# A change to a kernel

A Trainium2 kernel in raw Bass. Each change is traced through the code before it is run; then its result is given, and at the end why.

## The inputs

From the reference program:

~~~python
D_MODEL = 1024
BATCH = 1
SEQ = 512
DEPTH = 1
GRID_W = 64
CTX_LEN = 256
D_CONV = 512
CONV_W = 3
D_RWKV = 512
HEAD_SIZE = 64
N_RWKV_HEADS = D_RWKV // HEAD_SIZE
D_MIX = D_CONV + D_RWKV
D_DECAY_LORA = 64
D_AAA_LORA = 64
D_GATE_LORA = 128
COL_SIZES = (D_CONV, D_CONV, D_CONV, D_RWKV, D_RWKV, D_RWKV, D_GATE_LORA, D_DECAY_LORA, D_DECAY_LORA, D_AAA_LORA, D_AAA_LORA)
COL_SPLITS = (512, 1024, 1536, 2048, 2560, 3072, 3200, 3264, 3328, 3392)
D_IN_PROJ = 3 * D_CONV + 3 * D_RWKV + D_GATE_LORA + 2 * D_DECAY_LORA + 2 * D_AAA_LORA
N_KEYS = 128
N_EXPERTS = N_KEYS * N_KEYS
PEER_HEADS = 8
PEER_TOPK = 16
D_QUERY = 256
D_HALF = D_QUERY // 2
PEER_CHUNK = 128
NORM_EPS = 1e-6
LNX_EPS = 64e-5
kernel_name = 'hybrid_conv_rwkv7_peer_dit_layer'
_drawn_inputs = setup_inputs
def setup_inputs(seed: int = 0) -> dict:
    key = jax.random.key(seed)
    ks = jax.random.split(key, 25)
    L, D = DEPTH, D_MODEL
    def nrm(k, shape, s):
        return jax.random.normal(k, shape, jnp.float32) * s
    return {
        'x': nrm(ks[0], (BATCH, SEQ, D), 1.0),
        'c': nrm(ks[1], (BATCH, D), 1.0),
        'ctx': nrm(ks[2], (BATCH, CTX_LEN, D), 1.0),
        'c_ctx': nrm(ks[3], (D,), 1.0),
        'w_mod': nrm(ks[4], (L, D, 6 * D), 0.5 * D ** -0.5),
        'b_mod': nrm(ks[5], (L, 6 * D), 0.01),
        'norm_gains': 1.0 + nrm(ks[6], (L, 4, D), 0.05),
        'w_in': nrm(ks[7], (L, D, D_IN_PROJ), D ** -0.5),
        'w_out': nrm(ks[8], (L, D_MIX, D), D_MIX ** -0.5),
        'conv_w': nrm(ks[9], (L, CONV_W, D_CONV), CONV_W ** -0.5),
        'tshift_mu': jax.random.uniform(ks[10], (L, 2, 3, D_RWKV), jnp.float32, 0.0, 0.5),
        'decay_w0': jax.random.uniform(ks[11], (L, 2, D_RWKV), jnp.float32, -6.0, 0.0),
        'decay_w2': nrm(ks[12], (L, 2, D_DECAY_LORA, D_RWKV), 0.5 * D_DECAY_LORA ** -0.5),
        'iclr_a0': nrm(ks[13], (L, 2, D_RWKV), 0.5),
        'iclr_a2': nrm(ks[14], (L, 2, D_AAA_LORA, D_RWKV), 0.5 * D_AAA_LORA ** -0.5),
        'gate_w2': nrm(ks[15], (L, D_GATE_LORA, D_RWKV), D_GATE_LORA ** -0.5),
        'k_k': 0.85 + nrm(ks[16], (L, D_RWKV), 0.05),
        'k_a': 1.0 + nrm(ks[17], (L, D_RWKV), 0.05),
        'r_k': nrm(ks[18], (L, N_RWKV_HEADS, HEAD_SIZE), 0.1),
        'lnx_g': 1.0 + nrm(ks[19], (L, D_RWKV), 0.05),
        'lnx_b': nrm(ks[20], (L, D_RWKV), 0.01),
        'peer_wq': nrm(ks[21], (L, D, PEER_HEADS * D_QUERY), D ** -0.5),
        'peer_subkeys': nrm(ks[22], (L, PEER_HEADS, 2, N_KEYS, D_HALF), D_HALF ** -0.5),
        'peer_u': nrm(ks[23], (L, N_EXPERTS, D), D ** -0.5),
        'peer_v': nrm(ks[24], (L, N_EXPERTS, D), D ** -0.5),
    }
def setup_inputs(seed=0):
    import zlib
    import numpy as np
    out = dict(_drawn_inputs(seed))
    spreads = {}
    factors = {'lnx_b': 5.396}
    for name, (base, spread) in spreads.items():
        noise = np.random.default_rng([zlib.crc32(name.encode()), seed]).standard_normal(out[name].shape)
        drawn = base * np.exp(spread * noise) if base else spread * noise
        out[name] = __import__('jax').numpy.asarray(drawn.astype(out[name].dtype))
    for name, factor in factors.items():
        out[name] = (out[name] * factor).astype(out[name].dtype)
    return out
~~~

## The kernel

This version passes the check below. Parts that the changes do not touch are left out, as marked.

~~~python
import concourse.bass as bass
from concourse import mybir
from contextlib import ExitStack
F32 = mybir.dt.float32
U32 = mybir.dt.uint32
ALU = mybir.AluOpType
ACT = mybir.ActivationFunctionType
AX = mybir.AxisListType
P = 128
D = 1024
KT = D // P
T = 512
TC = 256
TT = T + TC
NT = T // P
NTC = TC // P
GRID = 64
DH = 64
PAIRS = 4
# ... lines 20 to 23 left out
MOD_SLABS = [(0, 256), (256, 512), (768, 512), (1280, 512), (1792, 256)]
# ... lines 25 to 29 left out
TOPK = 16
# ... lines 31 to 33 left out
NCAND = sum(m * w for _, m, w in ROWS)
(MP_R, MP_K, MP_V, MN_R, MN_K, MN_V, W0_F, W0_B, A0_F, A0_B, K_K, K_A, R_K, LNX_G, LNX_B,
 CV0, CV1, CV2) = range(18)
NPAR = 18
# ... lines 38 to 50 left out
def _layer(nc, stack, x, c, ctx_in, c_ctx, w_mod, b_mod, norm_gains, w_in, w_out, conv_w, tshift_mu,
# ... lines 52 to 56 left out
    psum_all = stack.enter_context(nc.psum_tensor("banks", [P, 8 * 512], F32))
    psum = [psum_all[:, 512 * i:512 * i + 512] for i in range(8)]
    class Cut:
        def __init__(self, at, end=ARENA):
            self.at, self.end = at, end
        def __call__(self, *shape):
# ... lines 63 to 70 left out
            elif len(shape) == 3:
                a = a.rearrange("p (a b c) -> p a b c", b=shape[1], c=shape[2])
            elif len(shape) == 4:
# ... lines 74 to 78 left out
    ident = keep(P)
    xn = keep(NT, D)
    head_ones = keep(P)
    mix_diag = keep(P)
    par = keep(PAIRS + 1, NPAR)
# ... lines 84 to 95 left out
    ctxn = cut(NTC, D)
    wm = [cut(KT, w) for _, w in MOD_SLABS[:-1]]
    modrow = cut(2 * D)
    prow = cut(P)
    prow2 = cut(P)
    xs = cut(NTC + NT, D)
    pcolA = cut(P)
# ... lines 103 to 112 left out
    wm.append(cut(KT, MOD_SLABS[-1][1]))
# ... lines 114 to 159 left out
    QQ = [cut(2, NB * P) for _ in range(2)]
# ... lines 161 to 164 left out
    LE0, LO0, SV0 = (cut(2, NB * P) for _ in range(3))
    IK0 = cut(2, NB, P)
    LE1, LO1, SV1 = (cut(2, NB * P) for _ in range(3))
# ... lines 168 to 172 left out
    LE2, LO2, SV2 = (cut(2, NB * P) for _ in range(3))
# ... lines 174 to 270 left out
    latents_loaded = [sem(f"latents_loaded{i}") for i in range(NT)]
    context_loaded = [sem(f"context_loaded{i}") for i in range(NTC)]
    wmod_loaded = [sem(f"wmod_loaded{i}") for i in range(len(MOD_SLABS))]
    constants_made = sem("constants_made")
    silu_made = sem("silu_made")
    part_pick_made = sem("part_pick_made")
    params_transposed = sem("params_transposed")
    param_columns_made = sem("param_columns_made")
    mod_products = sem("mod_products")
    mod_rows_moved = sem("mod_rows_moved")
# ... lines 281 to 284 left out
    normed_rows = sem("normed_rows")
    rows_transposed = sem("rows_transposed")
# ... lines 287 to 377 left out
    expert_weights = sem("expert_weights")
    weight_diagonals = sem("weight_diagonals")
    experts_added = sem("experts_added")
    h2_current = sem("h2_current")
    final_scalar = sem("final_scalar")
    final_vector = sem("final_vector")
    output_stored = sem("output_stored")
    passed = sem("waits_passed")
    block = stack.enter_context(nc.Block())
    x_v = x[0].rearrange("(t p) d -> t p d", p=P)
    ctx_v = ctx_in[0].rearrange("(t p) d -> t p d", p=P)
    wmod_v = w_mod[0].rearrange("(p k) n -> p k n", k=KT)
    win_v = w_in[0].rearrange("(k p) n -> p k n", p=P)
    def credit(engine, semaphore, n):
        engine.sem_inc(semaphore, n)
    def apart(engine):
        engine.sem_inc(passed, 1)
    W1, W2 = [psum[0], psum[2]], [psum[1], psum[3]]
    C1, C2 = psum[4], psum[5]
    B = [psum[6], psum[7]]
    ORDER = [[0, 1, 2], [0, 2, 1]]
    ITEMS = [[0, 1, 2, 3], [3, 2, 1, 0]]
    FP = {"g": 1, "nT": 2, "bkT": 3, "vT": 4}
    FS = {"m": 1, "bk": 2, "v": 3}
    FV = {"ge": 1, "go": 2}
    BP = {"a0": 1, "z0": 2, "a1": 3, "t0": 4, "x1": 5, "q": 6}
    BS = {"x0": 1, "q": 2}
    BV = {"a0": 1, "z0": 2, "a1": 3, "x1": 4}
    NFP, NFS, NFV, NBP, NBS, NBV = (len(t) for t in (FP, FS, FV, BP, BS, BV))
    SUB_STEPS = 2 * (SUB - 2) + 2
    NBLK = 3 * PAIRS
    def bcast(m, rows, cols):
        w = cols.stop - cols.start
        return m[rows, cols].unsqueeze(1).broadcast_to([rows.stop - rows.start, NB, w])
# ... lines 412 to 418 stand in the diff
            do(m, m + 2 if m + 2 < NBLK else None, m - 1 if m else None)
        tail()
    def head_step(g, k):
        return 6 * g + k + (1 if g >= 3 else 0)
    def head_rows(g):
        if g < 3:
            return ysum[:, g], ysum[:, 3]
        x = [slice(0, 2), slice(2, NXC)][g - 3]
        return ysum[:, 3, x], head_squares[:, x]
    def head_stats(g, i):
        n = [NXC, NXC, NXC, 2, NXC - 2][g]
        return gn_stats[:, 16 * g + 8 * i:16 * g + 8 * i + n]
    def spread_stats(g, i):
        a = head_stats(g, i)
        return a.unsqueeze(2).broadcast_to([P, a.shape[1], DH])
    def sum_heads(dve, g):
        y, _ = head_rows(g)
        nc.vector.tensor_reduce(head_stats(g, 0), y, AX.X, ALU.add).then_inc(head_norm_vector, 1)
        dve.wait_ge(head_norm_vector, head_step(g, 1))
        nc.vector.tensor_scalar(head_stats(g, 0), head_stats(g, 0), 1.0 / DH, None, ALU.mult).then_inc(head_norm_vector, 1)
    def center_heads(dve, g):
        y, _ = head_rows(g)
        dve.wait_ge(head_norm_vector, head_step(g, 2))
        nc.vector.tensor_tensor(y, y, spread_stats(g, 0), ALU.subtract).then_inc(head_norm_vector, 1)
    def square_heads(act, g):
        y, squares = head_rows(g)
        act.wait_ge(head_norm_vector, head_step(g, 3))
        nc.scalar.activation(squares, y, ACT.Square).then_inc(head_norm_scalar, 1)
    def sum_squares(dve, g):
        _, squares = head_rows(g)
        dve.wait_ge(head_norm_scalar, 2 * g + 1)
        nc.vector.tensor_reduce(head_stats(g, 1), squares, AX.X, ALU.add).then_inc(head_norm_vector, 1)
    def root_heads(act, g):
        act.wait_ge(head_norm_vector, head_step(g, 4))
        nc.scalar.activation(head_stats(g, 1), head_stats(g, 1), ACT.Sqrt, bias=eps[:, 2:3], scale=1.0 / DH).then_inc(head_norm_scalar, 1)
    def scale_heads(dve, g):
        y, _ = head_rows(g)
# ... lines 456 to 478 left out
    def sync4(sp, conv_load):
# ... lines 480 to 532 left out
        def do(m, nxt, chain):
# ... lines 534 to 548 left out
            if m == NBLK - 2:
                for d in range(2):
                    sp.wait_ge(front_products[d], NFP * NBLK)
                for t in range(NT):
# ... lines 553 to 630 left out
    def pool4(pool):
# ... lines 632 to 635 left out
        def identities(k):
            for rows in (LOW, HIGH):
                placed[0] += 1
                nc.gpsimd.tensor_copy(IK[k][rows, :, :, rows], ident[rows, rows].unsqueeze(1).unsqueeze(1).broadcast_to(
                    [DH, 2, NB, DH])).then_inc(identities_placed, 1)
                pool.wait_ge(identities_placed, placed[0])
        S = slice(0, 8 * 2 * NB)
# ... lines 643 to 703 left out
    def scalar4(act, conv_copy):
        def copies(mm, i, which):
# ... lines 706 to 715 left out
            elif (cb, i) == (2, 3):
# ... lines 717 to 813 left out
    def vector4(dve, conv_rows):
# ... lines 815 to 879 left out
        def do(m, nxt, chain):
# ... lines 881 to 912 left out
            elif 0 < p < PAIRS - 1 and b == 2:
# ... lines 914 to 930 left out
    def tensor4(pe, conv_product):
# ... lines 932 to 979 left out
        def turn_pair(p, nxt):
            pe.wait_ge(head_norm_vector, head_step(p, 6))
            pe.wait_ge(front_scalar[0], NFS * NBLK if nxt is None else NFS * nxt + FS["bk"])
            for t in range(4):
                m = nc.tensor.transpose(W2[0][:, P * t:P * t + P], two_chunks(p, t), ident)
# ... lines 985 to 995 left out
        def head_turns(bank, left, s):
            four(lambda i: by_head(lambda rows: bank[rows, DH * i:DH * i + DH], lambda rows: left[rows, i],
                                   lambda rows: ident[rows, rows]), s)
# ... lines 999 to 1012 left out
        def turn_inputs(m, d):
            four(lambda i: nc.tensor.transpose(W2[d][:, P * i:P * i + P], BKs[m % 2][:, d, i], ident), front_products[d])
            pe.wait_ge(values_loaded[d], 16 * m + 16)
            pe.wait_ge(front_scalar[d], NFS * m + FS["m"])
            four(lambda i: nc.tensor.transpose(W1[d][:, P * i:P * i + P], VSs[:, d, i], ident), front_products[d])
# ... lines 1018 to 1113 left out
    def sync5(sp):
# ... lines 1115 to 1140 left out
        sp.wait_ge(mixer_output, NT)
# ... lines 1142 to 1186 left out
    def square_rows(act, t):
        act.wait_ge(norm1_vector, 4 * t + 3)
        nc.scalar.activation(norm_row(t), xn[:, t, :], ACT.Square, accum_out=stats5[:, 4 * t + 2:4 * t + 3]).then_inc(norm1_scalar, 1)
        act.wait_ge(norm1_scalar, 4 * t + 3)
        nc.scalar.activation(stats5[:, 4 * t + 3:4 * t + 4], stats5[:, 4 * t + 2:4 * t + 3], ACT.Sqrt, bias=eps[:, 0:1],
                             scale=1.0 / D).then_inc(norm1_scalar, 1)
# ... lines 1193 to 1229 left out
    def scalar5(act):
# ... lines 1231 to 1249 left out
        square_rows(act, 0)
# ... lines 1251 to 1257 left out
        move_tiles(PAIRS - 1, slice(1, NT), psum[1][:, 0:3 * P]).then_inc(y_moved, 1)
# ... lines 1259 to 1297 left out
    def turn_rows(pe, t):
        for h in range(2):
            if t == 0:
                pe.wait_ge(h2_rows, 2 * h + 2)
            for k in range(4):
                m = nc.tensor.transpose(psum[h][:, P * k:P * k + P], norm_row(t)[:, P * (4 * h + k):P * (4 * h + k) + P], ident)
# ... lines 1304 to 1307 left out
    def tensor5(pe):
        def subkeys(b):
            if b == 2:
                pe.wait_ge(subkeys_moved, 1)
            elif b == 3:
                pe.wait_ge(y_moved, 2 * PAIRS)
            for i in range(4):
                m = nc.tensor.transpose(psum[SUBKEY_BANKS[b]][:, P * i:P * i + P], skn[:, 4 * b + i], ident)
            m.then_inc(subkeys_transposed, 1)
        def queries(h):
# ... lines 1318 to 1321 left out
            elif h == 1:
                pe.wait_ge(wq_low, 48)
            elif h == 4:
# ... lines 1325 to 1343 left out
        nc.tensor.transpose(psum[4][:, 0:P], two_chunks(PAIRS - 1, 0), ident).then_inc(y_transposed, 1)
# ... lines 1345 to 1362 left out
        for t in range(1, NT):
            m = nc.tensor.transpose(psum[1][:, P * (t - 1):P * t], two_chunks(PAIRS - 1, t), ident)
# ... lines 1365 to 1379 left out
    NSL = TOPK
    FROM_SBUF = 3
    V_LAG = 4
    LAST_HEAD = NT * HEADS - 1
# ... lines 1384 to 1386 left out
    PRODUCTS = NSL * LAST_HEAD + len(MULTIPLIED)
# ... lines 1388 to 1393 left out
    def tiles6(engine, body, tail):
        for t in range(NT):
# ... lines 1396 to 1402 left out
    def sync6(sp):
        for t in range(NT - 1):
            sp.wait_ge(final_vector, 4 * t + 8)
            sp.dma_start(out_v[t], out_tile).then_inc(output_stored, 16)
        for h in range(2):
            sp.wait_ge(final_vector, 4 * (NT - 1) + 7 + 2 * h)
            sp.dma_start(out_v[NT - 1][:, 512 * h:512 * h + 512], out_tile[:, 512 * h:512 * h + 512]).then_inc(output_stored, 16)
        sp.wait_ge(output_stored, 16 * NT + 32)
    def pool6(pool):
        def gather(kind, g, hi, j, first):
            ring, table, sems, used = [(u_ring, peer_u[0], u_rows, dots), (v_ring, peer_v[0], v_rows, experts_added)][kind]
            if not (first and hi == 0 and j < RING):
                pool.wait_ge(used, NSL * g + j + 1 - RING)
# ... lines 1416 to 1418 left out
        def body(t, first):
            for h in range(HEADS):
# ... lines 1421 to 1425 left out
                for j in range(NSL):
                    if first and (h, j) == (0, NSL // 2):
# ... lines 1428 to 1431 left out
                    if first and h == 0:
# ... lines 1433 to 1436 left out
                        if j == NSL - 1:
# ... lines 1438 to 1440 left out
                    elif first and h == 1:
                        if j >= RING + V_LAG:
                            gather(1, 0, 0, j - V_LAG, True)
                    elif j >= V_LAG:
                        gather(1, g - 1, (h - 1) % HEADS, j - V_LAG, False)
                    else:
                        gather(1, g - 2, (h - 2) % HEADS, NSL - V_LAG + j, False)
        def tail():
            for j in range(NSL - V_LAG, NSL):
                gather(1, LAST_HEAD - 1, HEADS - 2, j, False)
            for j in LAST_ROWS:
# ... lines 1452 to 1454 left out
                pool.wait_ge(dots, NSL * LAST_HEAD + j + 1)
                row, landed, _ = last_row(j)
# ... lines 1457 to 1460 left out
    def scalar6(act):
        def diags(g, hp, js):
            for j in js:
                if not (isinstance(g, int) and g == 0 and j < 4):
                    act.wait_ge(experts_added, NSL * g + j - 3)
                nc.scalar.activation(diag[:, j % 4], ident, ACT.Identity, scale=expert_w[:, hp % 2, j:j + 1]).then_inc(weight_diagonals, 1)
        def last_diagonals():
            act.wait_ge(expert_weights, LAST_HEAD + 1)
            for k, j in enumerate(MULTIPLIED):
                act.wait_ge(experts_added, NSL * LAST_HEAD + k - 3)
                nc.scalar.activation(diag[:, k % 4], ident, ACT.Identity,
                                     scale=expert_w[:, LAST_HEAD % 2, j:j + 1]).then_inc(weight_diagonals, 1)
        def finish_last():
            t = NT - 1
            nc.scalar.activation(final_stats[:, 5:6], eps[:, 0:1], ACT.Sqrt)
            act.wait_ge(experts_added, PRODUCTS + 1)
            nc.scalar.activation(tail_squares, psum_all[:, 6 * 512:8 * 512], ACT.Square, accum_out=final_stats[:, 0:1]).then_inc(final_scalar, 1)
            act.wait_ge(final_scalar, 4 * t + 1)
            nc.scalar.activation(final_stats[:, 3:4], final_stats[:, 0:1], ACT.Sqrt, bias=eps[:, 0:1], scale=1.0 / D).then_inc(final_scalar, 1)
        def exps(g):
            act.wait_ge(experts_chosen, g + 1)
            act.wait_ge(probabilities, 2 * g)
            nc.scalar.activation(prob, top[:, g % 2], ACT.Exp, bias=neg_largest[:, g % 2:g % 2 + 1],
                                 accum_out=exp_sum[:, 0:1]).then_inc(probabilities_raised, 1)
        def take_outputs(t):
            act.wait_ge(experts_added, NSL * HEADS * (t + 1))
            act.wait_ge(output_stored, 16 * t + 16)
            nc.scalar.activation(out_tile, psum_all[:, 6 * 512:8 * 512], ACT.Identity).then_inc(final_scalar, 1)
            act.wait_ge(final_scalar, 4 * t + 1)
            act.wait_ge(final_vector, 4 * t + 4)
            for h in range(2):
                i = nc.scalar.activation(square_dump[:, 0:512], out_tile[:, 512 * h:512 * h + 512], ACT.Square,
                                         accum_out=final_stats[:, h:h + 1])
                i.then_inc(final_scalar, 1)
                if h == 0:
                    act.wait_ge(final_scalar, 4 * t + 2)
        def root_of_squares(t):
            act.wait_ge(final_vector, 4 * t + 5)
            nc.scalar.activation(final_stats[:, 3:4], final_stats[:, 2:3], ACT.Sqrt, bias=eps[:, 0:1], scale=1.0 / D).then_inc(final_scalar, 1)
        def late_query(i):
            act.wait_ge(late_queries, i + 1)
            nc.scalar.activation(qB[:, i % 2], LATE_QUERY_BANKS[i % 2][:, 0:3 * P], ACT.Identity).then_inc(late_queries_moved, 1)
        def late_scores(i):
            act.wait_ge(late_scores_done, i + 1)
            nc.scalar.activation(SC[:, 1:NT, i, :], v3(LATE_SCORE_BANKS[i % 2][:, 0:3 * P]), ACT.Identity).then_inc(late_scores_moved, 1)
        def body(t, first):
            for h in range(HEADS):
                g = t * HEADS + h
                late = late_head(t, h)
                if first and h == 1:
                    square_rows(act, 1)
                    act.wait_ge(expert_weights, 1)
                    diags(0, 0, range(4))
                    square_outputs(act, 2, 0)
                    diags(0, 0, range(4, 8))
                    square_rows(act, 2)
                    diags(0, 0, range(8, 12))
                    square_outputs(act, 3, 0)
                elif first and h == 2:
                    square_rows(act, 3)
                    move_columns(act, 1)
                    move_columns(act, 2)
                    act.wait_ge(expert_weights, 2)
                    diags(1, 1, range(12))
                    move_columns(act, 3)
                elif late is not None:
                    act.wait_ge(expert_weights, g)
                    diags(g - 1, (h - 1) % HEADS, range(4))
                    late_query(2 * late)
                    diags(g - 1, (h - 1) % HEADS, range(4, 9))
                    if h == 1 and not first:
                        root_of_squares(t - 1)
                    late_scores(2 * late)
                    late_query(2 * late + 1)
                    diags(g - 1, (h - 1) % HEADS, range(9, 12))
                elif h or not first:
                    act.wait_ge(expert_weights, g)
                    diags(g - 1, (h - 1) % HEADS, range(8))
                    if h == 1 and not first:
                        root_of_squares(t - 1)
                    diags(g - 1, (h - 1) % HEADS, range(8, 12))
                if g + 1 < NT * HEADS:
                    exps(g + 1)
                nc.scalar.activation(final_stats[:, 6:7], eps[:, 0:1], ACT.Gelu)
                act.wait_ge(dots, NSL * (g + 1))
                if h == HEADS - 1 and t + 1 < NT:
                    nc.scalar.activation(h2cur, H2N[:, t + 1, :], ACT.Identity).then_inc(h2_current, 1)
                nc.scalar.activation(gelu_dot[:, h % 2], acts[:, h % 2], ACT.Gelu).then_inc(gelus, 1)
                if g and late is None:
                    diags(g - 1, (h - 1) % HEADS, range(12, NSL))
                elif g:
                    diags(g - 1, (h - 1) % HEADS, range(12, 14))
                    late_scores(2 * late + 1)
                    diags(g - 1, (h - 1) % HEADS, range(14, NSL))
# ... lines 1555 to 1560 left out
    def vector6(dve):
# ... lines 1562 to 1672 left out
        def topk_beside(g, j):
# ... lines 1674 to 1676 left out
            if g >= 2 and j < 7 and g + 1 < NT * HEADS:
                TOPK_STEPS[j + 8](g + 1)
            if g >= 1 and j >= 8 and g + 2 < NT * HEADS:
# ... lines 1680 to 1696 left out
            dve.wait_ge(final_vector, 4 * t + 7)
            nc.vector.tensor_tensor(out_tile, out_tile, xn[:, t, :], ALU.add).then_inc(final_vector, 1)
        def weigh(g):
            dve.wait_ge(gelus, g + 1)
            if g >= 2:
                dve.wait_ge(weight_diagonals, NSL * (g - 1))
            nc.vector.tensor_tensor(expert_w[:, g % 2], gelu_dot[:, g % 2], softmax_w[:, g % 2], ALU.mult).then_inc(expert_weights, 1)
        credit(dve, final_vector, 4)
        credit(dve, output_stored, 16)
        dve.wait_ge(rows_finished, 7)
        topk_in_halves()
        dve.wait_ge(y_moved, 2 * PAIRS)
        gate_tiles(dve, PAIRS - 1, slice(P, T), 2 * PAIRS)
        dve.wait_ge(rows_finished, 9)
        def body(t, first):
            for h in range(HEADS):
                g = t * HEADS + h
                if first and h == 0:
                    dve.wait_ge(h2_current, 1)
                if h >= 3 or not first:
                    dve.wait_ge(experts_added, NSL * (g - 2))
                for j in range(NSL):
                    if j == 1 and g:
                        weigh(g - 1)
                    if h == 1 and not first and j in (5, 13, 14, 15):
                        {5: sum_squares, 13: invert_root, 14: scale_outputs, 15: add_rows}[j](t - 1)
                    topk_beside(g, j)
                    if j == 2:
                        sum_inverted(g)
                    if j == 3:
                        softmax(g, h)
                    if h == 0 and not first and j == FROM_SBUF:
                        dve.wait_ge(h2_current, t + 1)
                    h2_row = H2N[:, t, :] if h == 0 and not first and j < FROM_SBUF else h2cur
# ... lines 1731 to 1745 stand in the diff
        def sum_rows():
            weigh(LAST_HEAD)
            dve.wait_ge(expert_weights, LAST_HEAD + 1)
            for k, j in enumerate(SUMMED):
                row, landed, n = last_row(j)
                weight = expert_w[:, LAST_HEAD % 2, j:j + 1]
                dve.wait_ge(landed, n)
                if k:
                    dve.wait_ge(tail_rows_summed, k)
                    i = nc.vector.scalar_tensor_tensor(tail_sum, row, weight, tail_sum, ALU.mult, ALU.add)
                else:
                    i = nc.vector.tensor_scalar(tail_sum, row, weight, None, ALU.mult)
                i.then_inc(tail_rows_summed, 1)
        def finish_last():
            t = NT - 1
            dve.wait_ge(final_scalar, 4 * t + 2)
            nc.vector.reciprocal(final_stats[:, 4:5], final_stats[:, 3:4]).then_inc(final_vector, 1)
            dve.wait_ge(output_stored, 16 * t + 16)
            dve.wait_ge(final_vector, 4 * t + 5)
            for h in range(2):
                cols = slice(512 * h, 512 * h + 512)
                nc.vector.scalar_tensor_tensor(out_tile[:, cols], PO[h][:, :], final_stats[:, 4:5],
                                               g2row[:, cols], ALU.mult, ALU.mult).then_inc(final_vector, 1)
                dve.wait_ge(final_vector, 4 * t + 6 + 2 * h)
                nc.vector.tensor_tensor(out_tile[:, cols], out_tile[:, cols], xn[:, t, cols], ALU.add).then_inc(final_vector, 1)
        def tail():
            sum_rows()
            finish_last()
        tiles6(dve, body, tail)
    def tensor6(pe):
        def experts(g, hp, js):
            for j in js:
                pe.wait_ge(weight_diagonals, NSL * g + j + 1)
                pe.wait_ge(v_rows[j % RING], 32 * g + 16 * (j // RING) + 16)
                for h in range(2):
                    m = nc.tensor.matmul(PO[h][:, :], diag[:, j % 4], v_ring[:, j % RING, 512 * h:512 * h + 512],
                                         start=hp == 0 and j == 0, stop=hp == HEADS - 1 and j == NSL - 1)
# ... lines 1783 to 1790 left out
        def late_query(i):
            pe.wait_ge(wq_loaded[i // 2 % 2], 16 * (i // 4) + 16)
            if i == 0:
                pe.wait_ge(h2_columns, 2 * NT)
            elif i % 2 == 0:
# ... lines 1796 to 1807 left out
        def body(t, first):
            for h in range(HEADS):
# ... lines 1810 to 1815 left out
                elif first and h == 1:
# ... lines 1817 to 1820 left out
                    experts(0, 0, range(8, NSL))
                elif first and h == 2:
# ... lines 1823 to 1826 left out
                    experts(1, 1, range(8, NSL))
                elif late is not None:
# ... lines 1829 to 1836 left out
                    experts(g - 1, (h - 1) % HEADS, range(13, NSL))
                else:
                    experts(g - 1, (h - 1) % HEADS, range(NSL))
        def last_products():
            for k, j in enumerate(MULTIPLIED):
                row, landed, n = last_row(j)
                pe.wait_ge(weight_diagonals, NSL * LAST_HEAD + k + 1)
# ... lines 1844 to 1848 left out
            for h in range(2):
                m = nc.tensor.matmul(PO[h][:, :], ident, tail_sum[:, 512 * h:512 * h + 512], start=False, stop=True)
# ... lines 1851 to 1856 left out
    def _(sp):
        sp.dma_start(cc[:, 0, :], c[0].rearrange("(p k) -> p k", k=KT)).then_inc(cond_loaded, 16)
        sp.dma_start(cc[:, 1, :], c_ctx.rearrange("(p k) -> p k", k=KT)).then_inc(cond_loaded, 16)
        def mod_slab(i):
            at, w = MOD_SLABS[i]
# ... lines 1862 to 1864 left out
        for t in range(NTC):
            sp.dma_start(ctxn[:, t, :], ctx_v[t]).then_inc(context_loaded[t], 16)
        sp.dma_start(prow[0:16, :], b_mod[0, 0:2048].rearrange("(r q) -> r q", q=P)).then_inc(param_rows_loaded, 16)
        sp.dma_start(prow[16:24, :], norm_gains[0, 0].rearrange("(r q) -> r q", q=P)).then_inc(param_rows_loaded, 16)
# ... lines 1869 to 1873 left out
        for n, row in enumerate(par_rows):
            sp.dma_start(prow2[4 * n:4 * n + 4, :], row.rearrange("(r q) -> r q", q=P)).then_inc(param_rows_loaded, 16)
# ... lines 1876 to 1879 left out
        for t in range(2, NT):
# ... lines 1881 to 1932 left out
    def _(pool):
# ... lines 1934 to 1939 left out
        put(nc.gpsimd.memset(ident, 0.0))
# ... lines 1941 to 1946 left out
        put(nc.gpsimd.affine_select(out=ident, in_=ident, compare_op=ALU.not_equal, fill=1.0, base=0,
                                    pattern=[[-1, P]], channel_multiplier=1))
        put(nc.gpsimd.memset(head_ones[0:DH, 0:DH], 1.0))
        put(nc.gpsimd.memset(head_ones[DH:P, DH:P], 1.0))
        assert pool_masks(pool) == n_masks
        pool.wait_ge(hT_latent, KT)
        pool.wait_ge(hT_context, KT)
        n[0] = 0
        for tile in (lora, kraw, vraw, rraw, VSb, KRb):
            put(nc.gpsimd.memset(tile, 0.0), pads_zeroed)
        nc.gpsimd.memset(row_pick, 0.0).then_inc(silu_spread, 1)
        pool.wait_ge(silu_spread, 2)
        for g in range(P // DT):
            nc.gpsimd.memset(row_pick[DT * g:DT * g + 1, :], 1.0).then_inc(silu_spread, 1)
            pool.wait_ge(silu_spread, 3 + g)
        put(nc.gpsimd.memset(scan_keep, 1.0), pads_zeroed)
        put(nc.gpsimd.memset(scan_keep.rearrange("p (n c) -> p n c", c=C)[:, :, 0:1], 0.0), pads_zeroed)
        def spills(p):
            pool.wait_ge(vs_ready, 2 * p + 2)
            apart(pool)
            pool.dma_start(vs_dram[p], VSb.rearrange("p a b -> p (a b)")).then_inc(spilled_done, 16)
            for d in range(2):
                pool.wait_ge(pair_dir_ready, 2 * p + d + 1)
                apart(pool)
                pool.dma_start(bk_dram[2 * p + d], BKb[:, d].rearrange("p a b -> p (a b)")).then_inc(spilled_done, 16)
                pool.dma_start(kr_dram[2 * p + d], KRb[:, d].rearrange("p a b -> p (a b)")).then_inc(spilled_done, 16)
        spills(0)
        with pool.Fori(1, PAIRS) as p:
            spills(p)
        for stage in later_stages["pool"]:
            stage(pool)
    @block.scalar
    def _(act):
        act.wait_ge(cond_loaded, 32)
        nc.scalar.activation(ccs, cc, ACT.Sigmoid).then_inc(silu_made, 1)
        act.wait_ge(constants_made, 6)
        def move_mod_rows(i):
# ... lines 1984 to 1995 stand in the diff
            else:
                act.wait_ge(latents_loaded[i - NTC], 16)
                src = xn[:, i - NTC, :]
            nc.scalar.activation(sq, src, ACT.Square, accum_out=ssq[:, i:i + 1]).then_inc(square_sums, 1)
# ... lines 2000 to 2006 stand in the diff
            act.wait_ge(rows_transposed, [2, 2, 2, 2, 4, 5, 7, 8][k])
            nc.scalar.activation(hT[:, k, TC:TT], psum[LATENT_BANKS[k]][:, 0:T], ACT.Identity, bias=shsc[:, k, 0:1],
                                 scale=tab[:, k, 0:1]).then_inc(hT_latent, 1)
        act.wait_ge(projections_made, 1)
        nc.scalar.activation(lo_w[:, TC:TT], psum[0][:, 0:T], ACT.Tanh)
        nc.scalar.activation(lo_w[:, 0:TC], psum[1][:, 0:TC], ACT.Tanh).then_inc(projections_evacuated, 1)
        act.wait_ge(projections_made, 2)
        nc.scalar.activation(lo_a[:, TC:TT], psum[2][:, 0:T], ACT.Identity)
        nc.scalar.activation(lo_a[:, 0:TC], psum[3][:, 0:TC], ACT.Identity).then_inc(projections_evacuated, 1)
        act.wait_ge(projections_made, 3)
        nc.scalar.activation(lo_g, psum[4][:, 0:T], ACT.Sigmoid).then_inc(projections_evacuated, 1)
        def move_parts(p, e):
            act.wait_ge(modulation_rows, 4 * p + 2 * e + 1)
            nc.scalar.activation(row_parts, psum[7][:, 0:T], ACT.Identity).then_inc(modulation_rows_moved, 1)
        def move_row(s):
            act.wait_ge(modulation_rows, 2 * s + 2)
            nc.scalar.activation(all_rows[:, bass.ds(s * T, T)], psum[7][:, 0:T], ACT.Identity).then_inc(modulation_rows_moved, 1)
        def pair(p, first):
            def aux(d, which):
                act.wait_ge(aux_products, 7 * p + [[1, 2], [4, 6]][d][which])
                if which == 0 and (d or not first):
                    act.wait_ge(decay_sums, 2 * p + d)
                if which == 1 and not first:
                    act.wait_ge(pair_dir_ready, 2 * p - 1 + d)
                dst, col = [decay_sig, aa[:, d]][which], 2 * which + d
                bx, bc = (0, 1) if (d, which) == (1, 0) else (5, 6)
                nc.scalar.activation(dst[:, TC:TT], psum[bx][:, 0:T], ACT.Sigmoid, bias=bias4[:, col:col + 1])
                nc.scalar.activation(dst[:, 0:TC], psum[bc][:, 0:TC], ACT.Sigmoid,
                                     bias=bias4[:, col:col + 1]).then_inc(aux_evacuated, 1)
            def factors(d):
                act.wait_ge(decay_sums, 2 * p + d + 1)
                if d or not first:
                    act.wait_ge(pair_dir_ready, 2 * p + d)
                nc.scalar.activation(e1, cum_before, ACT.Exp, scale=-DECAY)
# ... lines 2041 to 2074 left out
            nc.scalar.activation(VSb[DH:P, :, 0:DH], v_c[DH:P], ACT.Identity).then_inc(vs_ready, 1)
            act.wait_ge(aux_products, 7 * p + 5)
            nc.scalar.activation(gate[:, p, :], psum[2][:, 0:T], ACT.Identity).then_inc(aux_evacuated, 1)
            aux(1, 1)
            factors(1)
        pair(0, True)
        with act.Fori(1, PAIRS) as p:
            pair(p, False)
        act.wait_ge(pair_dir_ready, 2 * PAIRS)
        credit(act, conv_steps, 8)
        def conv_copy(q):
            act.wait_ge(projections_made, 3 * q + 3 * PAIRS + 4)
            act.wait_ge(conv_steps, 4 * q + 4)
            nc.scalar.activation(conv_in[q % 2], psum[CONV_BANKS[q][0]][:, 0:T], ACT.Identity).then_inc(projections_evacuated, 1)
        conv_copy(0)
        move_row(2 * PAIRS - 1)
        conv_copy(1)
        scalar4(act, conv_copy)
        for stage in later_stages["scalar"]:
            stage(act)
    @block.vector
    def _(dve):
        n_dv = [0]
        dve.wait_ge(silu_made, 1)
        dve.wait_ge(silu_spread, 1)
        nc.vector.tensor_tensor(silb[:, :, 0:2].rearrange("p k v -> p v k"), cc, ccs, ALU.mult).then_inc(silu_made, 1)
        dve.wait_ge(constants_made, 8)
        nc.vector.tensor_reduce(part_pick, ident.rearrange("p (g c) -> p c g", c=DT)[:, 0:2, :], mybir.AxisListType.X,
                                ALU.add).then_inc(part_pick_made, 1)
        def normed(t):
            src = ctxn[:, t, :] if t < NTC else xn[:, t - NTC, :]
            dve.wait_ge(roots_made, t + 1)
            nc.vector.reciprocal(rstd[:, t:t + 1], rstd[:, t:t + 1]).then_inc(normed_rows, 1)
            dve.wait_ge(normed_rows, 2 * t + 1)
            nc.vector.tensor_scalar(xs[:, t, :], src, rstd[:, t:t + 1], None, ALU.mult).then_inc(normed_rows, 1)
# ... lines 2110 to 2119 stand in the diff
            normed(t)
        dve.wait_ge(mod_products, len(MOD_SLABS) + 1)
        dve.wait_ge(param_columns_made, 3)
        nc.vector.tensor_tensor(shsc, psum[0][:, 0:32].rearrange("p (a b) -> p a b", b=2),
                                pcolA[:, 0:16].unsqueeze(2).broadcast_to([P, 16, 2]), ALU.add).then_inc(mod_columns_made, 1)
        dve.wait_ge(mod_columns_made, 1)
        nc.vector.tensor_scalar(tab, shsc[:, 8:16], 1.0, None, ALU.add).then_inc(mod_columns_made, 1)
        dve.wait_ge(mod_columns_made, 2)
        nc.vector.tensor_tensor(tab, tab, pcolA[:, 16:24].unsqueeze(2).broadcast_to([P, 8, 2]),
                                ALU.mult).then_inc(mod_columns_made, 1)
        dve.wait_ge(mod_columns_made, 3)
        for k in range(KT):
            dve.wait_ge(rows_transposed, [1, 1, 1, 1, 3, 3, 6, 6][k])
            nc.vector.tensor_scalar(hT[:, k, 0:TC], psum[CONTEXT_BANKS[k // 2]][:, TC * (k % 2):TC * (k % 2) + TC],
                                    tab[:, k, 1:2], shsc[:, k, 1:2], ALU.mult, ALU.add).then_inc(hT_context, 1)
        dve.wait_ge(pads_zeroed, 8)
        nc.vector.tensor_copy(bias4, par[:, 0, W0_F:W0_F + 4]).then_inc(pair_biases, 1)
        def chunks(a):
            return a.rearrange("p (n c) -> p n c", c=C)
        def pair(p, first):
            n_dv[0] = 0
            base = p * PAIR_STEPS
            def link(ins):
                n_dv[0] += 1
                ins.then_inc(vector_steps, 1)
                dve.wait_ge(vector_steps, base + n_dv[0])
            def shift(raw, off, cols, dst, dst0, c0, mp, mn):
                o = dst[:, dst0:dst0 + cols]
                link(nc.vector.tensor_scalar(o, raw[:, off:off + cols], pp[:, c0:c0 + 1], None, ALU.mult))
                link(nc.vector.scalar_tensor_tensor(o, raw[:, off - 1:off - 1 + cols], pp[:, mp:mp + 1], o, ALU.mult, ALU.add))
                return nc.vector.scalar_tensor_tensor(o, raw[:, off + 1:off + 1 + cols], pp[:, mn:mn + 1], o, ALU.mult, ALU.add)
            if not first:
                dve.wait_ge(aux_evacuated, 6 * p)
            nc.vector.tensor_copy(pp[:, 0:NPAR], par[:, p, :]).then_inc(pair_params, 1)
# ... lines 2154 to 2217 left out
        n = pair(0, True)
        assert n == PAIR_STEPS, n
        with dve.Fori(1, PAIRS) as p:
            pair(p, False)
        def rows_of(a):
            return a.rearrange("p (n c) -> p n c", c=GRID)
        def conv_rows(q):
            banks = CONV_BANKS[q]
            nc.vector.tensor_copy(pp[:, 0:NPAR], par[:, q, :]).then_inc(pair_params, 1)
            dve.wait_ge(pair_params, q + 6 * PAIRS + 1)
            dve.wait_ge(projections_evacuated, q + 3 * PAIRS + 4)
            dve.wait_ge(projections_made, 3 * q + 3 * PAIRS + 5)
            nc.vector.tensor_tensor(t2[:, 0:T], conv_in[q % 2], psum[banks[1]][:, 0:T], ALU.mult).then_inc(conv_steps, 1)
            dve.wait_ge(conv_steps, 4 * q + 9)
            nc.vector.tensor_scalar(cs[:, 0:T], t2[:, 0:T], pp[:, CV1:CV1 + 1], None, ALU.mult).then_inc(conv_steps, 1)
            dve.wait_ge(conv_steps, 4 * q + 10)
            z, o = rows_of(t2[:, 0:T]), rows_of(cs[:, 0:T])
            nc.vector.scalar_tensor_tensor(o[:, :, 1:], z[:, :, :-1], pp[:, CV0:CV0 + 1], o[:, :, 1:],
                                           ALU.mult, ALU.add).then_inc(conv_steps, 1)
            dve.wait_ge(conv_steps, 4 * q + 11)
            nc.vector.scalar_tensor_tensor(o[:, :, :-1], z[:, :, 1:], pp[:, CV2:CV2 + 1], o[:, :, :-1],
                                           ALU.mult, ALU.add).then_inc(conv_steps, 1)
            dve.wait_ge(conv_steps, 4 * q + 12)
            dve.wait_ge(projections_made, 3 * q + 3 * PAIRS + 6)
            nc.vector.tensor_tensor(yconv[:, q, :], psum[banks[2]][:, 0:T], cs[:, 0:T], ALU.mult).then_inc(stage3_vector_done, 1)
        for q in range(2):
            conv_rows(q)
        vector4(dve, conv_rows)
        for stage in later_stages["vector"]:
            stage(dve)
    @block.tensor
    def _(pe):
        pe.wait_ge(constants_made, 8)
        pe.wait_ge(silu_made, 2)
# ... lines 2252 to 2257 stand in the diff
                    m = nc.tensor.matmul(MOD_ROWS[i][DT * g:DT * g + DT], silb[:, k, :], wm[i][:, k, :], start=r == 0, stop=r == 1)
            m.then_inc(mod_products, 1)
        def mod_columns(i):
            at, w = MOD_SLABS[i]
            pe.wait_ge(mod_rows_moved, i + 1)
            for j in range(at // P, (at + w) // P):
                m = nc.tensor.matmul(psum[0][:, 2 * j:2 * j + 2], modrow[:, P * j:P * j + P], part_pick, start=True, stop=True)
            return m
        def turn_context(k):
            for t in range(NTC):
                at = TC * (k % 2) + P * t
                m = nc.tensor.transpose(psum[CONTEXT_BANKS[k // 2]][:, at:at + P], xs[:, t, P * k:P * k + P], ident)
# ... lines 2270 to 2299 stand in the diff
            turn_context(k)
            turn_context(k + 1).then_inc(rows_transposed, 1)
            for e in range(2):
                pe.wait_ge(hT_latent, k + e - 3)
                for t in range(NT):
                    m = turn_latent(k + e, t)
                m.then_inc(rows_transposed, 1)
        def project(j, bx, bc, loads):
            pe.wait_ge(win_loaded[j], loads)
            for k in range(KT):
                m = nc.tensor.matmul(psum[bx][:, 0:T], wring[:, j, k, :], hT[:, k, TC:TT], start=k == 0, stop=k == KT - 1)
                if bc is not None:
                    m = nc.tensor.matmul(psum[bc][:, 0:TC], wring[:, j, k, :], hT[:, k, 0:TC], start=k == 0, stop=k == KT - 1)
            m.then_inc(projections_made, 1)
        pe.wait_ge(win_loaded[0], 16)
        for k in range(KT):
            pe.wait_ge(hT_latent, k + 1)
            nc.tensor.matmul(psum[0][:, 0:T], wring[:, 0, k, :], hT[:, k, TC:TT], start=k == 0, stop=k == KT - 1)
            pe.wait_ge(hT_context, k + 1)
            m = nc.tensor.matmul(psum[1][:, 0:TC], wring[:, 0, k, :], hT[:, k, 0:TC], start=k == 0, stop=k == KT - 1)
            if k in (1, 3):
                later_columns(k + 3)
        m.then_inc(projections_made, 1)
        project(1, 2, 3, 16)
        project(2, 4, None, 16)
        def low_rank(d, which, bx=5, bc=6):
            src = [lo_w, lo_a][which]
            nc.tensor.matmul(psum[bx][:, 0:T], lora[:, d, which, :], src[:, TC:TT], start=True, stop=True)
            nc.tensor.matmul(psum[bc][:, 0:TC], lora[:, d, which, :], src[:, 0:TC], start=True, stop=True).then_inc(aux_products, 1)
        def parts_of_row(p, e, first):
            if first:
                pe.wait_ge(silu_spread, 2 + P // DT)
            else:
# ... lines 2333 to 2383 left out
        def conv_product(q, j, half=None):
            if half != 1:
                if j == 0:
                    pe.wait_ge(projections_evacuated, 3 * PAIRS + (3 if q < 2 else 3 + q))
                elif q >= 2 and j == 1:
                    pe.wait_ge(conv_steps, 4 * q + 5)
                elif q >= 2:
# ... lines 2391 to 2432 left out
~~~

## The check

Each version is built for the chip and then run in the instruction-level simulator with its race detector on. The run must end, and the outputs must be finite and agree with the reference within bounds. A version can fail by a data race, a semaphore race, a deadlock, NaN or inf, wrong values, a read of memory that it has not written, or a refusal by the build. The simulator fills memory that was never written with NaN and refuses most reads of bytes that still belong to an earlier tile. The race detector takes semaphore waits and drains, with what follows from them, as order. Queue order serves between TensorE's matmuls and transposes, except in the row-tile case below; on another engine it does not order a compute instruction's write after an earlier compute instruction's read, whatever the distance. It also counts as data races, when nothing orders them, two engines on one PSUM bank and 32-partition quadrant, reads included; two matmuls from different row tiles of one tiling mode into one bank and quadrant; and two Pool instructions in which different Q7 cores both read or both write the same 16 partitions, the cores being counted from each operand's start partition. A wait on an engine's compute instruction covers its earlier compute instructions. Most reads of SBUF or PSUM bytes last written under another tensor's name are refused, padding included.

## Change 1, to the kernel above

~~~diff
--- before.py
+++ after.py
@@ -412,7 +412,7 @@
     MOD_BLOCKS = [[0], [1], [2, 3]]
     CONTEXT_BANKS = [2, 5, 2, 5]
     LATENT_BANKS = [3, 4, 6, 7, 3, 4, 6, 7]
-    MOD_ROWS = [psum[6][:, 0:256], psum[7], psum[6], psum[3], psum[1][:, 0:256]]
+    MOD_ROWS = [psum[1][:, 0:w] for _, w in MOD_SLABS]
     LOW, HIGH, ALL = slice(0, DH), slice(DH, P), slice(0, P)
     def steps4(do, tail):
         for m in range(NBLK):
@@ -1731,15 +1731,15 @@
                     dve.wait_ge(u_rows[j % RING], 32 * g + 16 * (j // RING) + 16)
                     nc.vector.tensor_tensor_reduce(u_ring[:, j % RING, :], u_ring[:, j % RING, :], h2_row, 1.0, 0.0, ALU.mult, ALU.add,
                                                    acts[:, h % 2, j:j + 1]).then_inc(dots, 1)
-                    if first and (h, j) == (0, NSL - 1):
+                    if first and (h, j) == (1, 1):
                         norm_outputs(dve, 1)
-                    elif first and (h, j) == (1, 1):
+                    elif first and (h, j) == (1, 4):
                         norm_rows(dve, 1)
-                    elif first and (h, j) == (1, 5):
+                    elif first and (h, j) == (1, 8):
                         norm_outputs(dve, 2)
-                    elif first and (h, j) == (1, 11):
+                    elif first and (h, j) == (1, 12):
                         norm_rows(dve, 2)
-                    elif first and (h, j) == (1, NSL - 1):
+                    elif first and (h, j) == (2, 1):
                         norm_outputs(dve, 3)
                     elif first and (h, j) == (2, 5):
                         norm_rows(dve, 3)
@@ -1984,12 +1984,7 @@
             at, w = MOD_SLABS[i]
             act.wait_ge(mod_products, i + 1)
             nc.scalar.activation(modrow[:, at:at + w], MOD_ROWS[i], ACT.Identity).then_inc(mod_rows_moved, 1)
-        for i in range(NTC + NT):
-            if i == NTC:
-                move_mod_rows(0)
-                move_mod_rows(1)
-            elif i == NTC + 2:
-                move_mod_rows(2)
+        def row_root(i):
             if i < NTC:
                 act.wait_ge(context_loaded[i], 16)
                 src = ctxn[:, i, :]
@@ -2000,7 +1995,16 @@
             act.wait_ge(square_sums, i + 1)
             nc.scalar.activation(rstd[:, i:i + 1], ssq[:, i:i + 1], ACT.Sqrt, bias=eps[:, 0:1],
                                  scale=1.0 / D).then_inc(roots_made, 1)
+        move_mod_rows(0)
+        row_root(0)
+        row_root(1)
+        move_mod_rows(1)
+        row_root(2)
+        row_root(3)
+        move_mod_rows(2)
+        row_root(4)
         move_mod_rows(3)
+        row_root(5)
         move_mod_rows(4)
         act.wait_ge(mod_columns_made, 3)
         for k in range(KT):
@@ -2110,10 +2114,10 @@
         for t in range(NTC):
             normed(t)
         dve.wait_ge(params_transposed, 1)
-        nc.vector.tensor_copy(pcolA[:, 0:24], psum[1][:, 0:24]).then_inc(param_columns_made, 1)
+        nc.vector.tensor_copy(pcolA[:, 0:24], psum[0][:, 64:88]).then_inc(param_columns_made, 1)
         dve.wait_ge(params_transposed, 2)
         nc.vector.tensor_copy(par[:, 0:PAIRS].rearrange("p r i -> p i r"),
-                              psum[7][:, 0:4 * NPAR].rearrange("p (i r) -> p i r", r=PAIRS)).then_inc(param_columns_made, 1)
+                              psum[0][:, 96:96 + 4 * NPAR].rearrange("p (i r) -> p i r", r=PAIRS)).then_inc(param_columns_made, 1)
         dve.wait_ge(constants_made, 10)
         nc.vector.tensor_copy(mix_diag, head_ones).then_inc(param_columns_made, 1)
         for t in range(NTC, NTC + NT):
@@ -2252,6 +2256,8 @@
         def mod_rows(i):
             _, w = MOD_SLABS[i]
             pe.wait_ge(wmod_loaded[i], 16)
+            if i:
+                pe.wait_ge(mod_rows_moved, i)
             for r in range(2):
                 for g in range(P // DT):
                     k = 4 * r + g
@@ -2270,30 +2276,33 @@
             return m
         def turn_latent(k, t):
             return nc.tensor.transpose(psum[LATENT_BANKS[k]][:, P * t:P * t + P], xs[:, NTC + t, P * k:P * k + P], ident)
+        def turn_latents(t):
+            pe.wait_ge(normed_rows, 2 * (NTC + t + 1))
+            for k in range(4):
+                m = turn_latent(k, t)
+            return m
         mod_rows(0)
+        pe.wait_ge(part_pick_made, 1)
+        mod_columns(0)
         mod_rows(1)
-        pe.wait_ge(part_pick_made, 1)
         pe.wait_ge(normed_rows, 2 * NTC)
         for k in range(4):
             m = turn_context(k)
         m.then_inc(rows_transposed, 1)
-        mod_columns(0)
-        mod_rows(2)
         mod_columns(1)
         pe.wait_ge(param_rows_loaded, 16 * 20)
-        nc.tensor.transpose(psum[1][:, 0:24], prow[0:24, :], ident[0:24, 0:24]).then_inc(params_transposed, 1)
-        nc.tensor.transpose(psum[7][:, 0:4 * NPAR], prow2[0:4 * NPAR, :], ident[0:4 * NPAR, 0:4 * NPAR]).then_inc(params_transposed, 1)
+        nc.tensor.transpose(psum[0][:, 64:88], prow[0:24, :], ident[0:24, 0:24]).then_inc(params_transposed, 1)
+        nc.tensor.transpose(psum[0][:, 96:96 + 4 * NPAR], prow2[0:4 * NPAR, :], ident[0:4 * NPAR, 0:4 * NPAR]).then_inc(params_transposed, 1)
+        mod_rows(2)
+        turn_latents(0)
+        turn_latents(1)
+        pe.wait_ge(param_columns_made, 2)
+        mod_columns(2)
         mod_rows(3)
-        mod_columns(2)
-        pe.wait_ge(param_columns_made, 2)
-        pe.wait_ge(mod_rows_moved, 4)
-        for t in range(NT):
-            pe.wait_ge(normed_rows, 2 * (NTC + t + 1))
-            for k in range(4):
-                m = turn_latent(k, t)
-        m.then_inc(rows_transposed, 1)
+        turn_latents(2)
+        mod_columns(3)
+        turn_latents(3).then_inc(rows_transposed, 1)
         mod_rows(4)
-        mod_columns(3)
         mod_columns(4).then_inc(mod_products, 1)
         def later_columns(k):
             pe.wait_ge(hT_context, k - 2)
~~~

### Trace

1. The diff, hunk by hunk.
 - `MOD_ROWS`: all five slabs now land in `psum[1][:, 0:w]`; formerly in banks 6, 7, 6, 3, 1.
 - `vector6`: `norm_outputs(1..3)` and `norm_rows(1..2)` move to (1,1), (1,4), (1,8), (1,12), (2,1). Semaphores are those of the hidden helpers.
 - Scalar: the loop becomes `row_root(i)`, interleaved with `move_mod_rows(0..4)`. Touches `modrow`, `ssq`, `rstd`, `mod_rows_moved`, `roots_made`.
 - Vector: parameter copies now read `psum[0][:, 64:88]` and `psum[0][:, 96:96+72]`, formerly `psum[1]` and `psum[7]`.
 - Tensor: `mod_rows(i)` gains `pe.wait_ge(mod_rows_moved, i)`.
 - Tensor: new order, `turn_latents(t)`, both parameter transposes into `psum[0]`, and the block-wide `mod_rows_moved, 4` wait is removed.

2. Does reuse of bank 1 let a slab overwrite an unread one? `mod_rows(1)` waits `mod_rows_moved` 1, which `move_mod_rows(0)` raises on completing its read. Slab 2 waits 2, slab 3 waits 3, slab 4 waits 4. The reader waits `mod_products` i+1, raised by the last matmul of slab i. Writer and reader alternate at every slab. Widths 256, 512, 512, 512, 256 floats fit one 2 KiB bank. The groups write partitions `DT * g` onwards with `start=r == 0`; by the Trainium skill's PSUM page the clear covers only the quadrants written, so the groups at other quadrants keep their sums. Afterwards `psum[1]` is written by the w_in products, which follow `mod_columns(4)`, itself behind `mod_rows_moved` 5. That reuse is ordered.

3. Can the new order of waits lock? PE: `mod_rows(0)`, then `mod_columns(0)` waits moved 1. ACT starts with `move_mod_rows(0)`, needing only products 1.
 `mod_rows(1)` needs moved 1. The turns of context rows need `normed_rows` 4, which come from `row_root(0)` and `row_root(1)`, issued before `move_mod_rows(1)`.
 `mod_columns(1)` needs moved 2, present after ACT sees products 2.
 Middle: `turn_latents(0)` and `(1)` need `normed_rows` 6 and 8; the roots are `row_root(2)` and `(3)`, ahead of `move_mod_rows(2)`, and the vector engine reaches `normed(2)` after the parameter copies, whose transposes are already issued. `mod_columns(2)` needs moved 3, from products 3 already made.
 Last: `mod_rows(3)` needs moved 3; `turn_latents(2)` needs `normed_rows` 10, from `row_root(4)` between moves 2 and 3; `mod_columns(3)` needs moved 4; `turn_latents(3)` needs 12, from `row_root(5)` before move 4; slab 4 needs moved 4 and its move gives 5. No cycle appears. `mod_products` ends at 6, matching `len(MOD_SLABS) + 1`.

4. Do the latent turns meet a stale reader in banks 3, 4, 6, 7? The removed `mod_rows_moved, 4` wait protected slabs formerly in 3, 6, 7. No slab or parameter transpose occupies those banks now. `rows_transposed` still counts 1 after the context turns and 2 after `turn_latents(3)`, so the scalar waits of 2 for k = 0..3 still cover all four tiles.

5. Columns of `psum[0]`: modulation columns use 2j for j = 0..15, hence 0..31. The first transpose takes 64..87; the second takes 96..167, since 4 * 18 = 72. No bytes overlap. Each modulation matmul is a complete single group, so cleared `has_written` bits lose no partial sum. Values and shapes agree: `prow[0:24]` gives [128, 24] and `prow2[0:72]` gives [128, 72].

6. Bytes do not settle bank sharing. PE issues

 `nc.tensor.transpose(psum[0][:, 64:88], ...).then_inc(params_transposed, 1)`
 `nc.tensor.transpose(psum[0][:, 96:96 + 4 * NPAR], ...).then_inc(params_transposed, 1)`

 with no wait between them. The vector engine issues

 `dve.wait_ge(params_transposed, 1)`
 `nc.vector.tensor_copy(pcolA[:, 0:24], psum[0][:, 64:88])`

 and only afterwards waits for 2. Is the first copy ordered against the second transpose? At value 1 only the first transpose is known complete. The copy may then read bank 0, partitions 0..127, while the second transpose writes bank 0, partitions 0..127. The wait for 2 stands behind the copy and orders only the second copy. In the other direction, the PE's first wait on `param_columns_made` is 2, before `mod_columns(2)`, well after the second transpose. No edge exists either way.

7. Might another edge close it? Before its wait the vector engine has `normed(0)` and `normed(1)`, tied to ACT's roots; these say nothing of the second transpose. The PE's wait before the transposes is `param_rows_loaded` 320, a DMA count. Earlier `mod_rows_moved` waits concern ACT. The transposes' shared PE queue orders them with each other, not with a Vector read. The Trainium skill's PSUM page states that a TensorE write and a VectorE read in the same bank and quadrant collide even at disjoint columns. Before the change the two outputs were in banks 1 and 7, so the wait for 1 sufficed.

8. The second copy waits for 2, and the next PE writer of bank 0, `mod_columns(2)`, stands behind `param_columns_made` 2. That side is closed. `mod_columns(1)` precedes both transposes on the PE, so a wait on the first transpose covers it.

9. The `vector6` moves: `norm_outputs(1)` at (1,1) follows `weigh(0)`, whose `gelus` 1 ACT raises before its h == 1 body. ACT's `square_rows(1)` waits `norm1_vector` 7 and can be met later by vector steps. `norm_outputs(3)` at (2,1) follows `weigh(1)`, needing `gelus` 2, raised after `square_outputs(3, 0)`; `square_rows(3)` is at h == 2. The relative order of the calls is kept. The helper bodies and parts of `tensor6` are left out, so the internal counts cannot be tallied; no printed line shows a cycle.

10. Weighing: the slab reuse and the interleaving hold by their counts. The unordered pair in step 6 occurs near the start and is absent of any ordering edge on every schedule, so a detector that works by order should flag it as a PSUM bank conflict. Expected first failure: the copy out of `psum[0][:, 64:88]` against the transpose into `psum[0][:, 96:168]`.

Verdict before the run: it fails with a data race (chance of passing: 4 in 100).

### Result

The version failed with a data race.

~~~text
PsumBankConflict: PSUM bank conflict (core 0): DVE READ(banks) and the earlier PE WRITE(banks) both use PSUM bank 0, partitions 0-31, and nothing orders them: the earlier instruction is PE instruction #32 and engine DVE is only synchronized with PE instructions through #31.
Prior Instruction I-12908 :  PE Matmult out=[dt.float32@banks_set+96:[[4096, 128], [1, 72]]] in=[dt.float32@arena_set:[[53120, 72], [1, 72]], dt.float32@arena_set+38626:[[53120, 72], [1, 128]]] start_tensor_calc=True stop_tensor_calc=True is_transpose=True tile_size=(128, 128) tile_position=(0, 0)  update:S[params_transposed]++1
Current Instruction I-8436 : DVE TensorCopy wait:S[params_transposed]>=1 out=[dt.float32@arena_set+44898:[[53120, 128], [1, 24]]] in=[dt.float32@banks_set+64:[[4096, 128], [1, 24]]]  update:S[param_columns_made]++1
~~~

## Trying a fix

Step 6 found this fault. PE instruction #32 is the transpose into `psum[0][:, 96:168]` (`banks_set+96`); #31, the one into columns 64 to 87, gives `params_transposed` 1. The DVE copy from `banks_set+64` waits only for 1. It must wait for 2.

~~~diff
--- before.py
+++ after.py
@@ -2114,5 +2114,5 @@
         for t in range(NTC):
             normed(t)
-        dve.wait_ge(params_transposed, 1)
+        dve.wait_ge(params_transposed, 2)
         nc.vector.tensor_copy(pcolA[:, 0:24], psum[0][:, 64:88]).then_inc(param_columns_made, 1)
         dve.wait_ge(params_transposed, 2)
~~~

At count 2 both parameter transposes are complete before either Vector copy reads bank 0, and `mod_columns(2)` still waits for `param_columns_made` 2. No count changes. Both transposes stand on the PE before any wait for work after the copies, so no cycle arises. The remaining risk is a second fault behind the first: the left-out helpers of the moved `norm_outputs` and `norm_rows` calls, or left-out waits on the reordered slabs. Chance of passing: 87 in 100.

The patched version passed the check.

The check confirms that the one changed wait orders both parameter transposes before the first copy, and that the rest of the change passes beside it; no hunk was tested alone, and the patched version was not run on a chip. The patch cures the fault. It gives up only the overlap of the first copy with the second transpose. The old wait for 2 before the second copy stays, now redundant.

## Why change 1 failed

The columns are disjoint, but bank and quadrant are shared, and that decides the case, by the check's rule. Before the change the two outputs lay in `psum[1]` and `psum[7]`, which made the wait for 1 enough.

A chip would be exposed too. The Trainium skill's PSUM page gives `PSUM_COLLISION`, status 1004, for a TensorE write that meets a VectorE read in one bank and quadrant, with mostly wrong data for the reader. Whether the two overlap in time in this kernel was not tried.

The trace in hindsight. Steps 6 and 7 decided the case and hold: they named the pair of instructions and the missing wait before the run. Step 9 rested on left-out helper bodies and left the `vector6` counts open. The failing run stopped before it could settle them; the patched version passes with those moves in place, as it does with the bank 1 reuse of step 2 and the wait order of step 3. The recount of steps 3 and 5 holds: `mod_products` ends at 6, `normed_rows` is awaited at 4, 6, 8, 10 and 12, and the second transpose takes columns 96 to 167.

To carry over. When a change puts accesses of two engines into one PSUM bank and quadrant, recheck the order of every such pair, reads included, whatever columns they use. For a Vector read, each PE write there must be ordered before the read or after it, by waits or drains and what follows from them.
